# A change to a kernel

A Trainium2 kernel in raw Bass. Each change is traced through the code before it is run; then its result is given, and at the end why.

## The inputs

From the reference program:

~~~python
D_MODEL = 2048
BATCH = 1
SEQ = 512
DEPTH = 1
DEC_BATCH = 8
DEC_SEQ = 1
PAST_LEN = 4096
PAGE_SIZE = 128
GROUP_WIDTH = D_MODEL // 4
SSD_WIDTH = GROUP_WIDTH
SSD_HEAD_DIM = 64
SSD_HEADS = SSD_WIDTH // SSD_HEAD_DIM
SSD_GROUPS = 2
SSD_STATE = 64
SSD_CONV = 4
SSD_CHUNK = 128
XBC_WIDTH = SSD_WIDTH + 2 * SSD_GROUPS * SSD_STATE
S5_WIDTH = GROUP_WIDTH
S5_CH = 16
S5_GROUPS = S5_WIDTH // S5_CH
S5_STATE = 64
SC_WIDTH = GROUP_WIDTH
SC_CONV = 3
POOL_WIDTH = GROUP_WIDTH
POOL_WINDOWS = (2, 4, 8, 16)
POOL_GROUP = POOL_WIDTH // len(POOL_WINDOWS)
POOL_HIST = max(POOL_WINDOWS) - 1
N_MEM = 256
XA_HEADS = 4
XA_HEAD_DIM = D_MODEL // XA_HEADS
D_FF = 4 * D_MODEL
EPS = 1e-6
IN_SPLIT_SIZES = (SSD_WIDTH, XBC_WIDTH, SSD_HEADS, S5_WIDTH, SC_WIDTH, SC_WIDTH, SC_WIDTH, POOL_WIDTH)
IN_WIDTH = sum(IN_SPLIT_SIZES)
kernel_name = 'hymba_ssd_s5_conv_pool_step'
~~~

The reference program's inputs, by name, type and shape:

~~~text
x_prompt: float32 [1, 512, 2048]
x_sample: float32 [8, 1, 2048]
mem_prompt: float32 [1, 256, 2048]
state_ssd_conv: float32 [1, 8, 3, 768]
state_ssd: float32 [1, 8, 8, 64, 64]
state_s5_re: float32 [1, 8, 32, 64]
state_s5_im: float32 [1, 8, 32, 64]
state_sconv: float32 [1, 8, 2, 512]
state_pool: float32 [1, 8, 15, 512]
cache_mem_k: float32 [1, 8, 256, 4, 512]
cache_mem_v: float32 [1, 8, 256, 4, 512]
norm_mix_g: float32 [1, 2048]
w_in: float32 [1, 2048, 3848]
ssd_conv_w: float32 [1, 4, 768]
ssd_conv_b: float32 [1, 768]
ssd_dt_bias: float32 [1, 8]
ssd_a_log: float32 [1, 8]
ssd_d: float32 [1, 8]
s5_lam_re: float32 [1, 32, 64]
s5_lam_im: float32 [1, 32, 64]
s5_log_dt: float32 [1, 32]
s5_b_re: float32 [1, 32, 64, 16]
s5_b_im: float32 [1, 32, 64, 16]
s5_c_re: float32 [1, 32, 16, 64]
s5_c_im: float32 [1, 32, 16, 64]
s5_d: float32 [1, 512]
s5_w_glu: float32 [1, 512, 512]
s5_b_glu: float32 [1, 512]
sc_conv_w: float32 [1, 3, 512]
pool_w: float32 [1, 4, 128, 128]
pool_scale: float32 [1, 512]
mix_out_g: float32 [1, 2048]
w_out: float32 [1, 2048, 2048]
norm_xa_g: float32 [1, 2048]
norm_mem_g: float32 [1, 2048]
w_q: float32 [1, 2048, 2048]
w_k: float32 [1, 2048, 2048]
w_v: float32 [1, 2048, 2048]
w_o: float32 [1, 2048, 2048]
norm_mlp_g: float32 [1, 2048]
w_up: float32 [1, 2048, 8192]
w_down: float32 [1, 8192, 2048]
final_norm_g: float32 [2048]
~~~

## The kernel

This version passes the check below. Parts that the changes do not touch are left out, as marked.

~~~python
from contextlib import ExitStack
import numpy as np
import concourse.bass as bass
from concourse import mybir
from concourse.alu_op_type import AluOpType as ALU
F32 = mybir.dt.float32
F32R = mybir.dt.float32r
ACT = mybir.ActivationFunctionType
AX = mybir.AxisListType
P = 128
D = 2048
KT = D // P
SEQ = 512
NS = 8
TOK = SEQ + NS
HALF = TOK // 2
NMEM = 256
GW = 512
GT = GW // P
DFF = 4 * D
EPS = 1e-6
# ... lines 22 to 24 left out
NC = SEQ // CH
NST = 16
# ... lines 27 to 31 left out
C_Z, C_XBC, C_DT, C_U5, C_B, C_C, C_HV, C_POOL = 0, 512, 1280, 1288, 1800, 2312, 2824, 3336
IN_W = 3848
T_KV, T_OUT, T_Q, T_O, T_MLP = 15, 31, 39, 47, 55
# ... lines 35 to 38 left out
PI2_B = float((np.float32(2 * np.pi - PI2_A).view(np.uint32) & np.uint32(0xFFFFE000)).view(np.float32))
# ... lines 40 to 46 stand in the diff
def constants():
# ... lines 48 to 66 left out
        self.eng, self.own, self.n, self.loop_i, self.per = eng, own, {}, [], {}
    def __call__(self, ins, sem=None):
        sem = sem or self.own
        ins.then_inc(sem, 1)
        self.n[sem] = self.n.get(sem, 0) + 1
        at = self.n[sem]
        for i, per in self.loop_i:
# ... lines 74 to 78 left out
        _, per = self.loop_i.pop()
        for k, c in per.items():
            self.n[k] = self.n.get(k, 0) + c * (turns - 1)
# ... lines 82 to 87 stand in the diff
    bscr = nc.dram_tensor("bscr", [NS, 2, P], F32, kind="Internal").ap()
    dscr = nc.dram_tensor("dscr", [128], F32, kind="Internal").ap()
    yscr = nc.dram_tensor("yscr", [NS, NH, 64], F32, kind="Internal").ap()
    base = 1152
    R_H = base
    R_A = R_H + KT * TOK * 4
    R_B = R_A + 2 * KT * TOK * 4
# ... lines 95 to 97 left out
    def at(name, shape, off, dt=F32):
        return nc.alloc_sbuf_tensor_at(name, shape, dt, offset=off)
    def small(name, shape, dt=F32):
# ... lines 101 to 108 left out
    with ctx:
        def sem(name):
            return ctx.enter_context(nc.semaphore(name))
# ... lines 112 to 127 left out
        fl = at("fl", [P, KT, TOK], R_B + LO, F32R)
        raw = at("raw", [P, 2, 1024], R_W)
# ... lines 130 to 136 stand in the diff
        s5nat = at("s5nat", [NS, 2, D], R_H)
        cvnat = at("cvnat", [24, 768], R_H + 16640)
        scnat = at("scnat", [16, GW], R_H + 16640 + 3072)
        plnat = at("plnat", [NS * PH, GW], R_H + 16640 + 5120)
        memh = at("memh", [P, KT, NMEM], R_B, F32R)
        meml = at("meml", [P, KT, NMEM], R_B + 16384, F32R)
        dte = at("dte", [NH, 3, TOK], R_H + 16640)
        bnat = at("bnat", [P, 2, NST, 16], R_B)
        cnat = at("cnat", [P, 2, 4, 64], R_B + 2048)
        bexp = at("bexp", [P, 2, NST, 2, 16], R_B + 4096)
        cexp = at("cexp", [P, 2, 4, 2, 64], R_B + 8192)
# ... lines 148 to 164 stand in the diff
        xb = at("xb", [P, 6, 528], R_A + 33152)
        tb = at("tb", [P, NC, P], R_A + 33152)
# ... lines 167 to 193 left out
        hs = at("hs", [P, 32, 64], BU + 25600)
# ... lines 195 to 202 left out
        idn = small("idn", [P, P])
        ones = small("ones", [P, P])
        causal = small("causal", [P, P])
        mks = small("mks", [P, 112])
        gains = small("gains", [P, 6, KT])
# ... lines 208 to 210 left out
        c4 = small("c4", [P, 4, 4])
        dtb = small("dtb", [NH, 4])
        rB = small("rB", [P, TOK])
        ssq = small("ssq", [P, TOK])
        sqt = small("sqt", [P, TOK])
# ... lines 216 to 223 left out
        h0 = small("h0", [P, 2, NST, NS])
# ... lines 225 to 228 left out
        s5o = small("s5o", [P, 2, NS + 1, NST])
        rmem = small("rmem", [P, 8])
        s5p = small("s5p", [P, 8, NST])
# ... lines 232 to 240 left out
        aux = ctx.enter_context(nc.psum_tensor("aux", [P, 4, 512], F32))
# ... lines 242 to 245 left out
        s.pair_ev = sem("pair_ev")
# ... lines 247 to 252 left out
        s.mem_in = sem("mem_in")
        s.st_in = sem("st_in")
        s.s5_in = sem("s5_in")
# ... lines 256 to 261 left out
        s.tile_free = sem("tile_free")
# ... lines 263 to 273 left out
        s.dt_mm = sem("dt_mm")
# ... lines 275 to 282 stand in the diff
        s.mem_sq = sem("mem_sq")
        s.mem_inv = sem("mem_inv")
# ... lines 285 to 295 stand in the diff
        s.pj1 = sem("pj1")
# ... lines 297 to 320 left out
        s.dt_act = sem("dt_act")
# ... lines 322 to 329 stand in the diff
        s.sm_ev = sem("sm_ev")
# ... lines 331 to 400 left out
        pj = (s.pj0, s.pj1)
# ... lines 402 to 411 left out
        def lin_tile(b):
# ... lines 413 to 418 stand in the diff
            return C_U5 + P * t if t < 20 else P * (t - 20)
# ... lines 420 to 422 left out
        def _(sp):
# ... lines 424 to 427 left out
            sp.dma_start(xnat[0:NS, 4, :], io["x_sample"]).then_inc(x_in[0], 16)
            def load_first(pos):
# ... lines 430 to 432 left out
                slot = FIRST[pos]
# ... lines 434 to 441 left out
            def load_pair(T, w, col, k0=0, turned=0):
                load_slots(T, w, col, range(4), k0, turned)
# ... lines 444 to 446 left out
            def dma(out, in_, sm):
                sp.dma_start(out, in_).then_inc(sm, 16)
# ... lines 449 to 457 left out
            dma(mks[:], consts_ap[:, 384:496], s.cst2_in)
# ... lines 459 to 469 stand in the diff
                    for u in range(8):
# ... lines 471 to 474 left out
            def load_piece(hd, i):
# ... lines 476 to 485 left out
                src = io["cache_k" if kv == 0 else "cache_v"][b].rearrange("(m p) n -> p m n", p=P)
# ... lines 487 to 527 left out
        def _(pool):
            step = Steps(pool, s.pool_own)
            def lo_unit(T, slot):
                pool.wait_ge(s.w_hi, 4 * T + slot + 1)
                pool.tensor_tensor(wlo[:, slot, :], raw[:, slot % 2, :], whi[:, slot, :].bitcast(F32),
                                   ALU.subtract).then_inc(s.w_lo, 1)
            def lo_first(pos):
                pool.wait_ge(s.w_hi, pos + 1)
                pool.tensor_tensor(wlo[:, FIRST[pos], :], raw[:, pos % 2, :], whi[:, FIRST[pos], :].bitcast(F32),
                                   ALU.subtract).then_inc(s.w_lo, 1)
# ... lines 538 to 559 stand in the diff
            for k in range(KT):
                pool.wait_ge(s.sq_done, k + 1)
# ... lines 562 to 575 stand in the diff
        def _(act):
            step = Steps(act, s.act_own)
            def hi_units(first, last, T0=T_KV):
                for g in range(first, last):
                    slot, n = g % 4, 4 * T0 + g
                    act.wait_ge(raw_rdy[slot % 2], 16 * (n // 2 + 1))
                    act.wait_ge(s.pe_unit, n - 3)
                    act.activation(whi[:, slot, :], raw[:, slot % 2, :], ACT.Copy).then_inc(s.w_hi, 1)
# ... lines 584 to 588 left out
            def hi_slots(T, slots):
                for slot in slots:
                    act.wait_ge(raw_rdy[slot % 2], 32 * T + 16 * (slot // 2 + 1))
                    act.wait_ge(s.pe_unit, 4 * T + (slot - 3))
                    act.activation(whi[:, slot, :], raw[:, slot % 2, :], ACT.Copy).then_inc(s.w_hi, 1)
            def dma(out, in_, sm):
                act.dma_start(out, in_).then_inc(sm, 16)
# ... lines 596 to 628 left out
            for k in range(KT):
                for pos in ((0, 1), (2,), (3,))[k] if k < 3 else ():
                    hi_first(pos)
                if k == 12:
                    act.wait_ge(s.cst2_in, 96)
                    act.activation(dwh[:], dwt[:], ACT.Copy).then_inc(s.dt_hi, 1)
# ... lines 635 to 638 left out
            def root(n):
                act.wait_ge(s.inv_done, n + 1)
                act.activation(rB[:], rB[:], ACT.Sqrt).then_inc(s.r_ready, 1)
# ... lines 642 to 647 stand in the diff
            for i, g in enumerate(("s5_c_re", "s5_c_im")):
# ... lines 649 to 657 left out
            act.wait_ge(s.s5_ask, 1)
# ... lines 659 to 681 stand in the diff
                    src = stg[:, t % 2, :] if t >= 6 else (sqt[:], ssq[:])[t % 2]
                    dma(uscr[in_row(t):in_row(t) + P, :], src, pj[t % 2])
            def kv_store(b):
                act.wait_ge(s.tile_free, O_KV + b + 1)
# ... lines 686 to 692 stand in the diff
                    act.wait_ge(s.dt_ask, 1)
                    act.activation(dte[:, 1, :], dte[:, 1, :], ACT.Exp).then_inc(s.dt_act, 1)
                    act.activation(dtb[:, 2:3], dtb[:, 1:2], ACT.Exp).then_inc(s.dt_act, 1)
            for i in range(2):
                act.wait_ge(pj[i], 16 * 13)
# ... lines 698 to 979 left out
        def _(pe):
# ... lines 981 to 1012 left out
            for k in range(KT + 2):
# ... lines 1014 to 1032 left out
                if kk >= 0:
                    pe.wait_ge(s.split_lo, kk + 1)
                    for i in range(2):
                        slot = 2 * i + kk // 8
# ... lines 1037 to 1049 left out
            for kk in range(KT):
                for n, (w, m) in enumerate(((dwh, xh), (dwh, xl), (dwl, xh))):
                    for f in range(2):
                        mm = pe.matmul(aux[0:NH, f, 0:HALF], w[:, kk, :], m[:, kk, HALF * f:HALF * f + HALF],
# ... lines 1054 to 1080 stand in the diff
                    if u == 0:
                        pe.wait_ge(s.tile_free, O_KV + b - 1)
                    slot = u % 4
                    pe.wait_ge(s.w_lo, 4 * T_KV + g + 1)
# ... lines 1085 to 1179 left out
            def w_in_unit(n):
                out_unit(2 + n // 4, n // 2 % 2, n % 2, 4 + n // 2, xh, xl, None, range(KT))
# ... lines 1182 to 1197 left out
            pe.wait_ge(s.s5_ask, 4)
            pe.wait_ge(s.inv_done, 1)
# ... lines 1200 to 1229 stand in the diff
            for i in range(4):
# ... lines 1231 to 1247 left out
            for i in range(6):
                r, c0 = 32 * (i // 3), P + P * (i % 3)
                mm = pe.matmul(aux[r:r + NS, 0, c0:c0 + P], xc[:, i, SEQ:TOK], idn[:], start=True, stop=True)
# ... lines 1251 to 1257 stand in the diff
                    mm = pe.matmul(aux[:, 2 + g, P * c:P * c + P], xc[r:r + 64, 4, CH * c:CH * c + CH],
# ... lines 1259 to 1262 left out
            for j in range(4):
# ... lines 1264 to 1267 left out
                else:
# ... lines 1269 to 1276 stand in the diff
                if i >= 1:
# ... lines 1278 to 1390 left out
        def _(v):
            step = Steps(v, s.dve_own)
            def tt(out, a, b, op, sm=None):
                step(v.tensor_tensor(out, a, b, op), sm)
            def ts(out, a, s1, s2=None, op0=ALU.mult, op1=None, sm=None):
                if op1 is None:
                    step(v.tensor_scalar(out, a, s1, None, op0), sm)
                else:
                    step(v.tensor_scalar(out, a, s1, s2, op0, op1), sm)
            def stt(out, a, sc, b, op0, op1, sm=None):
                step(v.scalar_tensor_tensor(out=out, in0=a, scalar=sc, in1=b, op0=op0, op1=op1), sm)
            def cp(out, a, sm=None):
                step(v.tensor_copy(out, a), sm)
# ... lines 1404 to 1423 left out
            def evict_u(t):
                v.wait_ge(s.pe_unit, 2 * t + 2)
                if t < 4:
                    out = u5[:, t, :]
                elif t < 6:
                    out = (sqt[:], ssq[:])[t % 2]
                else:
                    if t >= 8:
                        v.wait_ge(pj[t % 2], 16 * ((t - 4) // 2))
                    out = stg[:, t % 2, :]
# ... lines 1434 to 1439 stand in the diff
            v.wait_ge(s.s5_act, 1)
# ... lines 1441 to 1446 left out
            ts(a0, a0, -ROUND, None, ALU.add)
# ... lines 1448 to 1454 stand in the diff
            tt(s5p[:, 2, :], s5p[:, 0, :], ang[:, 1, 0, :], ALU.mult)
# ... lines 1456 to 1470 left out
            v.wait_ge(s.s5_in, 64)
            fr, fi = (sm[:, i, :].unsqueeze(2).to_broadcast([P, NST, 16]) for i in (5, 6))
            br, bi = bnat[:, 0, :, :], bnat[:, 1, :, :]
# ... lines 1474 to 1486 stand in the diff
            def doubling(tabl, k0, steps):
                step(v.memset(tabl[:, 0, :, 0:1], 1.0))
                step(v.memset(tabl[:, 1, :, 0:1], 0.0))
                for k in range(steps):
                    n = 1 << k
# ... lines 1492 to 1507 stand in the diff
            cp(convS[:].rearrange("p a b -> p (a b)"), aux[:, 0, 0:144])
# ... lines 1509 to 1564 stand in the diff
# ... lines 1565 to 1571 left out
            def softplus(part):
# ... lines 1573 to 1585 left out
                if part == 3:
# ... lines 1587 to 1605 stand in the diff
            cp(sde[:, 0:8], dtw[:, 1, SEQ:TOK])
# ... lines 1607 to 1645 left out
            v.wait_ge(s.tm_tr, 1)
            src = aux[:, 0, 0:128].rearrange("p (c j h) -> p c j h", c=NC, j=4)
            for j in range(3):
# ... lines 1649 to 1656 stand in the diff
                   causal[:].unsqueeze(1).to_broadcast([P, NC, CH]), ALU.mult, s.sm_ev)
# ... lines 1658 to 1664 left out
            def pool_rows(i, w):
# ... lines 1666 to 1670 left out
                src, dst = u, a
# ... lines 1672 to 1954 left out
def kernel(**inputs):
# ... lines 1956 to 1958 left out
    arrays, io = {}, {}
    for name, shape in _IN.items():
        a = np.ascontiguousarray(inputs[name]).reshape(shape)
        arrays["in_" + name] = a
        io[_SHORT.get(name, name)] = nc.dram_tensor("in_" + name, shape, mybir.dt.from_np(a.dtype), kind="ExternalInput").ap()
# ... lines 1964 to 1969 left out
~~~

## The check

Each version is built for the chip and then run in the instruction-level simulator with its race detector on. The run must end, and the outputs must be finite and agree with the reference within bounds. A version can fail by a data race, a semaphore race, a deadlock, NaN or inf, wrong values, a read of memory that it has not written, or a refusal by the build. The simulator fills memory that was never written with NaN and refuses most reads of bytes that still belong to an earlier tile. The race detector takes semaphore waits and drains, with what follows from them, as order. Queue order serves between TensorE's matmuls and transposes, except in the row-tile case below; on another engine it does not order a compute instruction's write after an earlier compute instruction's read, whatever the distance. It also counts as data races, when nothing orders them, two engines on one PSUM bank and 32-partition quadrant, reads included; two matmuls from different row tiles of one tiling mode into one bank and quadrant; and two Pool instructions in which different Q7 cores both read or both write the same 16 partitions, the cores being counted from each operand's start partition. A wait on an engine's compute instruction covers its earlier compute instructions. Most reads of SBUF or PSUM bytes last written under another tensor's name are refused, padding included.

## Change 1, to the kernel above

~~~diff
--- before.py
+++ after.py
@@ -40,7 +40,13 @@
 PI2_C = float(2 * np.pi - PI2_A - PI2_B)
 ROUND = 12582912.0
 PI_IN = 3.1415925
-S5_AT = [8 + (11 * st + 1) // 4 for st in range(16)]
+LC = 8
+NCH = SEQ // LC
+NY, NU = NCH + 1 + NS, NCH + 1 + 2 * NS
+S5_A = [8 + 8 * f for f in range(4)]
+S5_B = [n + 2 for n in S5_A]
+S5_C = [n + 4 for n in S5_A]
+MEM_AT = [45, 47, 49, 51]
 FIRST = (0, 2, 1, 3)
 NORM_ORDER = (1, 2, 3, 0)
 OUT_ORDER = (*range(8, 16), *range(4, 8), *range(0, 4))
@@ -82,6 +88,9 @@
 class Signals:
     pass
 def build(nc, io, consts_ap, outs):
+    su = nc.dram_tensor("su", [GT, P, TOK], F32, kind="Internal").ap()
+    fpad = nc.dram_tensor("fpad", [GT, P, P + (LC - 1) * 16], F32, kind="Internal").ap()
+    ysd = nc.dram_tensor("ysd", [GT, P, TOK], F32, kind="Internal").ap()
     xscr = nc.dram_tensor("xscr", [P, KT, TOK], F32, kind="Internal").ap()
     uscr = nc.dram_tensor("uscr", [IN_W, TOK], F32, kind="Internal").ap()
     zscr = nc.dram_tensor("zscr", [NS, GW], F32, kind="Internal").ap()
@@ -130,7 +139,8 @@
         whi = at("whi", [P, 4, 1024], R_W + 8192, F32R)
         wlo = at("wlo", [P, 4, 1024], R_W + 8192 + 16384, F32R)
         xnat = at("xnat", [P, 5, D], R_B)
-        mnat = at("mnat", [P, 2, D], R_B + 40960)
+        mnat = at("mnat", [P, 2, D], R_B + 32768)
+        msq = at("msq", [P, D], R_B + 24576)
         grow = at("grow", [6 * KT, P], R_B + 57344)
         prow = at("prow", [106, P], R_B + 57344 + 512)
         pair2 = at("pair2", [20, 2], R_B + 57344 + 1024)
@@ -148,17 +158,27 @@
         sm = at("sm", [P, 24, NST], R_B + 12288)
         ang = at("ang", [P, 4, 9, NST], R_B + 12288 + 1536)
         btmp = at("btmp", [P, 2, NST, 16], R_B + 12288 + 4096)
-        bT = at("bT", [P, 2, 4, P], R_H)
-        cT = at("cT", [P, 2, 4, P], R_H + 4096)
-        elo = at("elo", [P, 2, NST, 32], R_H + 23808)
-        ehi = at("ehi", [P, 2, NST, 16], R_H + 27904)
-        etmp = at("etmp", [P, 2, NST, 16], R_H + 29952)
+        b2 = at("b2", [P, 2, NST, 16], R_B + 18432)
+        c2 = at("c2", [P, 2, NST, 16], R_B + 20480)
+        apow = at("apow", [P, 2, NST, LC + 1], R_B + 22528)
+        eb = at("eb", [P, 2, 4, LC, 16], R_B + 23808)
+        ca = at("ca", [P, 2, 4, LC + 1, 16], R_B + 27904)
+        up = at("up", [P, 2, TOK], R_B + 27904)
+        etw = at("etw", [P, 2, 4, P], R_B + 8192)
+        etmp = at("etmp", [P, NST, 32], R_B + 16128)
+        ctmp = at("ctmp", [P, 4, LC + 1, 16], R_B + 16128)
+        tw = at("tw", [P, 8, P], R_H)
+        yc = at("yc", [P, 8, NY], R_H + 4096)
+        fw = at("fw", [P, P], R_H + 6432)
+        turn = at("turn", [P, 2, NST, NCH], R_H + 23808)
         BU = R_B + 32768
-        rot = at("rot", [P, 5, SEQ], BU)
-        tab = at("tab", [P, 2, 2, SEQ], BU + 10240)
+        uc = at("uc", [P, 32, NU], BU)
+        hc = at("hc", [P, 2, 4, NY], BU + 10368)
+        rot = at("rot", [P, 3, 4, NCH], BU + 12704)
+        y5 = at("y5", [P, TOK], BU + 15776)
         stg = at("stg", [P, 2, TOK], BU + 18432)
         u5 = at("u5", [P, GT, TOK], BU + 24704)
-        ptmp = at("ptmp", [P, SEQ], BU + 22592)
+        rho = at("rho", [P, 4, NCH], BU + 22592)
         kvst = at("kvst", [P, 2, 2, 512], R_A)
         xc = at("xc", [P, 6, TOK], R_A + 8192)
         dtw = at("dtw", [NH, 6, TOK], R_A + 20672)
@@ -275,8 +295,6 @@
         s.dt_ev = sem("dt_ev")
         s.st_tr = sem("st_tr")
         s.st_ev = sem("st_ev")
-        s.s5_tr = sem("s5_tr")
-        s.s5_ev = sem("s5_ev")
         s.mem_tr = sem("mem_tr")
         s.mem_hi = sem("mem_hi")
         s.mem_lo = sem("mem_lo")
@@ -285,11 +303,15 @@
         s.mem_r = sem("mem_r")
         s.s5_act = sem("s5_act")
         s.s5_ask = sem("s5_ask")
-        s.tab_rdy = sem("tab_rdy")
-        s.s5_bu = sem("s5_bu")
-        s.s5_rot = sem("s5_rot")
-        s.s5_h = sem("s5_h")
-        s.s5_c = sem("s5_c")
+        s.s5_mm = sem("s5_mm")
+        s.s5_dv = sem("s5_dv")
+        s.s5_ac = sem("s5_ac")
+        s.su_st = sem("su_st")
+        s.uc_in = sem("uc_in")
+        s.fp_st = sem("fp_st")
+        s.tw_in = sem("tw_in")
+        s.ys_st = sem("ys_st")
+        s.y5_in = sem("y5_in")
         s.s5_y = sem("s5_y")
         s.s5_fin = sem("s5_fin")
         s.pj0 = sem("pj0")
@@ -322,8 +344,6 @@
         s.dt_done = sem("dt_done")
         s.tm_tr = sem("tm_tr")
         s.tm_ev = sem("tm_ev")
-        s.tb_tr = sem("tb_tr")
-        s.tb_ev = sem("tb_ev")
         s.xt_tr = sem("xt_tr")
         s.xt_ev = sem("xt_ev")
         s.sc_mm = sem("sc_mm")
@@ -413,6 +433,12 @@
             return lin[:, 2 * b:2 * b + 2, 0:HALF]
         def kp(w):
             return w.rearrange("(k p) n -> p k n", p=P)
+        def mm_n(f, e):
+            return 1 + 5 * f + e
+        def dv_n(f, e):
+            return 1 + 4 * f + e
+        def ac_n(f, e):
+            return 5 * f + e
         def copied(k):
             return k + 1 + (k + 1) // 4
         def in_row(t):
@@ -459,11 +485,14 @@
             dma(dwt[:], kp(io["w_in"])[:, :, C_DT:C_DT + NH], s.cst2_in)
             dma(dtb[:, 0:1], io["ssd_dt_bias"].rearrange("(h a) -> h a", a=1), s.cst2_in)
             dma(dtb[:, 1:2], io["ssd_a_log"].rearrange("(h a) -> h a", a=1), s.cst2_in)
+            with sp.Fori(1, 10) as p:
+                load_pair(p, io["w_in"], 256 * p + C_U5)
+            with sp.Fori(0, 3) as p:
+                load_pair(p + 10, io["w_in"], 256 * p)
+            sp.wait_ge(s.s5_y, 4)
             for i in range(2):
                 sp.dma_start(mnat[:, i, :], io["mem"][P * i:P * i + P, :]).then_inc(s.mem_in, 16)
-            with sp.Fori(1, 10) as p:
-                load_pair(p, io["w_in"], 256 * p + C_U5)
-            with sp.Fori(0, 5) as p:
+            with sp.Fori(3, 5) as p:
                 load_pair(p + 10, io["w_in"], 256 * p)
             for m, w in enumerate(("w_v", "w_k")):
                 with sp.Fori(0, 4) as b:
@@ -538,22 +567,6 @@
             def lo_turn(T):
                 for slot in range(4):
                     lo_unit(T, slot)
-            def table(st):
-                if st == 0:
-                    pool.wait_ge(s.s5_ev, 1)
-                    pool.wait_ge(s.mem_lo, KT)
-                if st >= 2:
-                    pool.wait_ge(s.s5_h, st - 1)
-                c, sn = (tab[:, st % 2, i, :].rearrange("p (m r) -> p m r", r=32) for i in range(2))
-                t = ptmp[:, :].rearrange("p (m r) -> p m r", r=32)
-                hc, hs = (ehi[:, i, st, :].unsqueeze(2).to_broadcast([P, 16, 32]) for i in range(2))
-                lc, ls = (elo[:, i, st, :].unsqueeze(1).to_broadcast([P, 16, 32]) for i in range(2))
-                step(pool.tensor_tensor(c, hc, lc, ALU.mult))
-                step(pool.tensor_tensor(t, hs, ls, ALU.mult))
-                step(pool.tensor_tensor(c, c, t, ALU.subtract))
-                step(pool.tensor_tensor(sn, hs, lc, ALU.mult))
-                step(pool.tensor_tensor(t, hc, ls, ALU.mult))
-                step(pool.tensor_tensor(sn, sn, t, ALU.add), s.tab_rdy)
             step(pool.memset(ssq[:], 0.0))
             lo_first(0)
             lo_first(1)
@@ -562,14 +575,8 @@
                 step(pool.tensor_tensor(ssq[:], ssq[:], sqt[:], ALU.add), s.ss_done)
                 if k < 2:
                     lo_first(2 + k)
-            for T in range(1, 4):
+            with pool.Fori(1, T_KV) as T:
                 lo_turn(T)
-            table(0)
-            table(1)
-            for n in range(8, 52):
-                lo_unit(2 + n // 4, n % 4)
-                if n - 4 in S5_AT and S5_AT.index(n - 4) + 2 < NST:
-                    table(S5_AT.index(n - 4) + 2)
             with pool.Fori(T_KV, T_END) as T:
                 lo_turn(T)
         @block.scalar
@@ -642,6 +649,23 @@
             hi_slots(1, (0,))
             root(0)
             hi_slots(1, (1, 2, 3))
+            def chunked(t):
+                return t.rearrange("p (k j) -> p k j", j=LC)
+            def turned(t):
+                return t.rearrange("p (j k) -> p k j", j=LC)
+            def lanes(t):
+                return t.rearrange("(g c) n -> c g n", c=16)
+            def turn_u(f):
+                act.wait_ge(s.tile_free, f + 1)
+                if f == 2:
+                    act.wait_ge(s.su_st, 32)
+                step(act.activation(turned(up[:, f % 2, 0:SEQ]), chunked(u5[:, f, 0:SEQ]), ACT.Copy))
+                step(act.activation(up[:, f % 2, SEQ:TOK], u5[:, f, SEQ:TOK], ACT.Copy))
+                dma(su[f], up[:, f % 2, :], s.su_st)
+            turn_u(0)
+            turn_u(1)
+            act.wait_ge(s.pair_ev, 2)
+            dma(fpad.rearrange("f p n -> p f n")[:, :, 0:112], uc[:].rearrange("p a b -> p (a b)")[:, 0:448].rearrange("p (f n) -> p f n", f=4), s.fp_st)
             act.wait_ge(s.x_tr, KT)
             for i, g in enumerate(("s5_b_re", "s5_b_im")):
                 dma(bnat[:, i, :, :], io[g].rearrange("(i h) n k -> (h n) i k", h=2), s.s5_in)
@@ -659,23 +683,77 @@
             act.activation(s5p[:, 5, :], s5p[:, 5, :], ACT.Exp).then_inc(s.s5_act, 1)
             act.wait_ge(s.s5_ask, 2)
             act.activation(s5p[:, 0, :], sm[:, 0, :], ACT.Exp).then_inc(s.s5_act, 1)
+            for i in range(3):
+                act.activation(sm[:, 10 + i, :], sm[:, 0, :], ACT.Exp, scale=float(2 << i)).then_inc(s.s5_act, 1)
             act.wait_ge(s.s5_ask, 3)
             act.activation(ang[:, 1, :, :], ang[:, 0, :, :], ACT.Sin).then_inc(s.s5_act, 1)
             act.activation(ang[:, 2, :, :], ang[:, 0, :, :], ACT.Sin, scale=0.5).then_inc(s.s5_act, 1)
             hi_turn(2)
-            act.wait_ge(s.mem_in, 32)
-            for i in range(2):
-                step(act.activation(xnat[:, 4, :], mnat[:, i, :], ACT.Square, accum_out=rmem[:, i:i + 1]), s.mem_sq)
-            act.wait_ge(s.mem_inv, 1)
-            act.activation(rmem[:, 2:4], rmem[:, 2:4], ACT.Sqrt).then_inc(s.mem_r, 1)
-            hi_slots(3, (0,))
-            act.wait_ge(s.s5_ev, 1)
-            for k in range(KT):
-                if k in (4, 8, 12):
-                    hi_slots(3, (k // 4,))
-                act.wait_ge(s.mem_tr, k + 1)
-                act.activation(memh[:, k, :], aux[:, k % 4, 0:NMEM], ACT.Copy,
-                               scale=gains[:, 3, k:k + 1]).then_inc(s.mem_hi, 1)
+            turn_u(2)
+            turn_u(3)
+            act.wait_ge(s.su_st, 64)
+            act.wait_ge(s.fp_st, 16)
+            su2 = su.rearrange("f p n -> (f p) n")
+            for i in range(LC):
+                dma(uc[16 * i:16 * i + 16, :, 0:NCH], lanes(su2)[:, :, NCH * (LC - 1 - i):NCH * (LC - i)], s.uc_in)
+            dma(uc[112:128, :, NCH + 1:NY], lanes(su2)[:, :, SEQ:TOK], s.uc_in)
+            dma(uc[0:16, :, NY:NU], lanes(su2)[:, :, SEQ:TOK], s.uc_in)
+            def s5_weights(f):
+                act.wait_ge(s.s5_mm, mm_n(f, 1))
+                for c in range(2):
+                    act.activation(etw[:, c, :, :].rearrange("p a b -> p (a b)"), aux[:, c, :], ACT.Copy).then_inc(s.s5_ac, 1)
+                act.wait_ge(s.s5_mm, mm_n(f, 2))
+                act.wait_ge(s.fp_st, 16 * (f + 1))
+                act.activation(fw[:], aux[:, 2, 0:P], ACT.Copy).then_inc(s.s5_ac, 1)
+                act.wait_ge(s.s5_ac, ac_n(f, 3))
+                dma(fpad[f][:, 112:240], fw[:], s.fp_st)
+            def s5_toeplitz(f):
+                act.wait_ge(s.fp_st, 16 * (f + 2))
+                for i in range(LC):
+                    dma(tw[16 * i:16 * i + 16, :, :], lanes(fpad[f])[:, :, 16 * i:16 * i + P], s.tw_in)
+            def s5_rows_out(f):
+                if f >= 1:
+                    act.wait_ge(s.ys_st, 144 * f)
+                for i in range(2):
+                    act.wait_ge(s.s5_mm, mm_n(f, 4 + i))
+                    act.activation(yc[:, 4 * i:4 * i + 4, :].rearrange("p a b -> p (a b)"), aux[:, 2 + i, 0:4 * NY],
+                                   ACT.Copy).then_inc(s.s5_ac, 1)
+                act.wait_ge(s.s5_ac, ac_n(f, 5))
+                for j in range(LC):
+                    dma(lanes(ysd[f])[:, :, NCH * j:NCH * j + NCH], yc[16 * j:16 * j + 16, :, 0:NCH], s.ys_st)
+                dma(lanes(ysd[f])[:, :, SEQ:TOK], yc[0:16, :, NCH + 1:NY], s.ys_st)
+            def s5_rows_in(f):
+                act.wait_ge(s.ys_st, 144 * (f + 1))
+                if f >= 1:
+                    act.wait_ge(s.s5_y, f)
+                dma(y5[:], ysd[f], s.y5_in)
+            def s5_act(n):
+                for at_, what in ((S5_A, s5_weights), ([m + 1 for m in S5_A], s5_toeplitz),
+                                  (S5_C, s5_rows_out), ([m + 1 for m in S5_C], s5_rows_in)):
+                    if n in at_:
+                        what(at_.index(n))
+            def mem_rows(g):
+                for k in range(4 * g, 4 * g + 4):
+                    act.wait_ge(s.mem_tr, k + 1)
+                    act.activation(memh[:, k, :], aux[:, k % 4, 0:NMEM], ACT.Copy,
+                                   scale=gains[:, 3, k:k + 1]).then_inc(s.mem_hi, 1)
+            def hi_s5(T):
+                for slot in range(4):
+                    n = 4 * (T - 2) + slot
+                    hi_slots(T, (slot,))
+                    s5_act(n - 3)
+                    if n == 48:
+                        act.wait_ge(s.mem_in, 32)
+                        for i in range(2):
+                            step(act.activation(msq[:], mnat[:, i, :], ACT.Square, accum_out=rmem[:, i:i + 1]), s.mem_sq)
+                        mem_rows(0)
+                    if n == 50:
+                        mem_rows(1)
+                    if n == 51:
+                        mem_rows(2)
+                        mem_rows(3)
+                        act.wait_ge(s.mem_inv, 1)
+                        act.activation(rmem[:, 2:4], rmem[:, 2:4], ACT.Sqrt).then_inc(s.mem_r, 1)
             def store_u(T):
                 for t in (2 * T, 2 * T + 1):
                     act.wait_ge(s.tile_free, t + 1)
@@ -686,7 +764,9 @@
                 dst = outs["p_mem_v" if b < 4 else "p_mem_k"].rearrange("(m p) n -> p m n", p=P)
                 dma(dst[:, :, 512 * (b % 4):512 * (b % 4) + 512], kvst[:, b % 2, :, :], kv_out[b % 2])
             for T in range(3, T_KV + 1):
-                if T > 3:
+                if T < T_KV:
+                    hi_s5(T)
+                else:
                     hi_turn(T)
                 store_u(T - 1)
                 if T == 5:
@@ -1054,27 +1134,44 @@
                                        start=(kk == 0 and n == 0), stop=(kk == KT - 1 and n == 2))
             mm.then_inc(s.dt_mm, 1)
             pair(1, 2, xh, xl)
-            def s5_in(st):
-                f, r = st // 4, 32 * (st % 4)
-                if st == 0:
-                    pe.wait_ge(s.mem_lo, KT)
-                    pe.wait_ge(s.tile_free, 4)
-                else:
-                    pe.wait_ge(s.s5_rot, st)
+            def s5_weights(f):
+                pe.wait_ge(s.s5_dv, dv_n(f, 1))
                 for c in range(2):
-                    pe.matmul(aux[:, c, :], bT[r:r + 32, c, f, :], u5[r:r + 32, f, 0:SEQ], start=True, stop=True)
-                    mm = pe.matmul(aux[:, 3, 8 * c:8 * c + 8], bT[r:r + 32, c, f, :], u5[r:r + 32, f, SEQ:TOK],
-                                   start=True, stop=True)
-                mm.then_inc(s.s5_bu, 1)
-            def s5_out(st):
-                f, r = st // 4, 32 * (st % 4)
-                pe.wait_ge(s.s5_h, st + 1)
-                for c in range(2):
-                    pe.matmul(aux[r:r + 32, 2, :], cT[:, c, f, r:r + 32], rot[:, 3 + c, :], start=(c == 0), stop=(c == 1))
-                for c in range(2):
-                    mm = pe.matmul(aux[r:r + 32, 3, 32:40], cT[:, c, f, r:r + 32], s5o[:, c, 0:NS, st],
-                                   start=(c == 0), stop=(c == 1))
-                mm.then_inc(s.s5_c, 1)
+                    for i in range(4):
+                        mm = pe.transpose(aux[:, c, P * i:P * i + P], eb[:, c, i, :, :].rearrange("p a b -> p (a b)"), idn[:])
+                mm.then_inc(s.s5_mm, 1)
+                pe.wait_ge(s.s5_dv, dv_n(f, 2))
+                if f >= 1:
+                    pe.wait_ge(s.s5_ac, ac_n(f - 1, 5))
+                for i in range(4):
+                    for c in range(2):
+                        mm = pe.matmul(aux[32 * i:32 * i + 32, 2, 0:P],
+                                       bexp[:, c, 4 * f + i, :, :].rearrange("p a b -> p (a b)"),
+                                       ca[:, c, i, 0:LC, :].rearrange("p a b -> p (a b)"), start=(c == 0), stop=(c == 1))
+                mm.then_inc(s.s5_mm, 1)
+            def s5_sums(f):
+                pe.wait_ge(s.s5_ac, ac_n(f, 2))
+                pe.wait_ge(s.uc_in, 160)
+                for i in range(4):
+                    for c in range(2):
+                        for hh in range(2):
+                            r = 64 * hh
+                            mm = pe.matmul(aux[r:r + 64, c, NU * i:NU * i + NU], etw[:, c, i, r:r + 64],
+                                           uc[:, 8 * f + 2 * i + hh, :], start=True, stop=True)
+                mm.then_inc(s.s5_mm, 1)
+            def s5_rows(f):
+                pe.wait_ge(s.s5_dv, dv_n(f, 4))
+                pe.wait_ge(s.s5_ac, ac_n(f, 3))
+                pe.wait_ge(s.tw_in, 128 * (f + 1))
+                for half in range(2):
+                    for g in range(4 * half, 4 * half + 4):
+                        i, r = g // 2, 64 * (g % 2)
+                        o = aux[:, 2 + half, NY * (g % 4):NY * (g % 4) + NY]
+                        pe.matmul(o, tw[:, g, :], uc[:, 8 * f + g, 0:NY], start=True, stop=False)
+                        for c in range(2):
+                            mm = pe.matmul(o, ca[r:r + 64, c, i, 1:LC + 1, :].rearrange("p a b -> p (a b)"),
+                                           hc[r:r + 64, c, i, :], start=False, stop=(c == 1))
+                    mm.then_inc(s.s5_mm, 1)
             def kv_units(first, last):
                 for g in range(first, last):
                     b, u = g // 8, g % 8
@@ -1200,30 +1297,23 @@
             pe.wait_ge(s.st_ev, 1)
             for c in range(2):
                 for f in range(4):
-                    pe.transpose(aux[:, 2 + c, P * f:P * f + P],
-                                 bexp[:, c, 4 * f:4 * f + 4, :, :].rearrange("p a b c -> p (a b c)"), idn[:])
                     mm = pe.transpose(aux[:, c, P * f:P * f + P], cexp[:, c, f, :, :].rearrange("p a b -> p (a b)"), idn[:])
-            mm.then_inc(s.s5_tr, 1)
-            pe.wait_ge(s.mem_in, 32)
-            pe.wait_ge(s.s5_ev, 1)
-            for k in range(KT):
-                if k >= 4:
-                    pe.wait_ge(s.mem_lo, k - 3)
-                for i in range(2):
-                    mm = pe.transpose(aux[:, k % 4, P * i:P * i + P], mnat[:, i, P * k:P * k + P], idn[:])
-                mm.then_inc(s.mem_tr, 1)
-                if k % 4 == 3:
-                    w_in_unit(4 + k // 4)
-            for n in range(8, 52):
-                if n in S5_AT:
-                    st = S5_AT.index(n)
-                    if st > 0:
-                        s5_out(st - 1)
-                        if st % 4 == 0:
-                            pe.wait_ge(s.s5_y, st // 4)
-                    s5_in(st)
+            mm.then_inc(s.s5_mm, 1)
+            def mem_turn(g):
+                if g == 0:
+                    pe.wait_ge(s.mem_in, 32)
+                for k in range(4 * g, 4 * g + 4):
+                    if k >= 4:
+                        pe.wait_ge(s.mem_lo, k - 3)
+                    for i in range(2):
+                        mm = pe.transpose(aux[:, k % 4, P * i:P * i + P], mnat[:, i, P * k:P * k + P], idn[:])
+                    mm.then_inc(s.mem_tr, 1)
+            for n in range(4, 52):
+                for at_, what in ((S5_A, s5_weights), (S5_B, s5_sums), (S5_C, s5_rows), (MEM_AT, mem_turn)):
+                    if n in at_:
+                        what(at_.index(n))
                 w_in_unit(n)
-            s5_out(NST - 1)
+            pe.wait_ge(s.mem_lo, KT)
             kv_units(0, 6)
             pe.wait_ge(s.glu_act, 4)
             pe.wait_ge(s.glu_in, 16)
@@ -1251,7 +1341,7 @@
             mm.then_inc(s.tm_tr, 1)
             for c in range(NC):
                 mm = pe.transpose(aux[:, 1, P * c:P * c + P], xc[:, 4, CH * c:CH * c + CH], idn[:])
-            mm.then_inc(s.tb_tr, 1)
+            mm.then_inc(s.tm_tr, 1)
             for g in range(2):
                 r = 64 * g
                 for c in range(NC):
@@ -1269,8 +1359,7 @@
                     pe.wait_ge(s.ea_act, j - 1)
                 pe.matmul(aux[:, 2 + j % 2, :], selG[:, j, :], dtw[:, 3, 0:SEQ], start=True, stop=True).then_inc(s.ea_mm, 1)
             kv_units(17, 20)
-            pe.wait_ge(s.tm_ev, 2)
-            pe.wait_ge(s.tb_ev, 1)
+            pe.wait_ge(s.tm_ev, 3)
             pe.wait_ge(s.pl_in, 16)
             for i in range(4):
                 pe.wait_ge(s.mx_pool, i + 1)
@@ -1434,6 +1523,8 @@
                 tt(halves(out), lin_tile(t % 2), halves(rB[:]), ALU.mult, s.tile_free)
             evict_u(0)
             evict_u(1)
+            step(v.memset(uc[:].rearrange("p a b -> p (a b)"), 0.0), s.pair_ev)
+            step(v.memset(hc[:].rearrange("p a b c -> p (a b c)"), 0.0))
             v.wait_ge(s.cst2_in, 96)
             v.wait_ge(s.par_ev, 7)
             step(v.tensor_copy(sm[:, 23, :], s5p[:, 5, :]), s.s5_ask)
@@ -1448,7 +1539,7 @@
             for c in (PI2_A, PI2_B, PI2_C):
                 stt(a3, a0, -c, a3, ALU.mult, ALU.add)
             ts(a0, a3, PI_IN, -PI_IN, ALU.min, ALU.max, s.s5_ask)
-            v.wait_ge(s.s5_act, 4)
+            v.wait_ge(s.s5_act, 7)
             tt(ang[:, 2, :, :], ang[:, 2, :, :], ang[:, 2, :, :], ALU.mult)
             ts(ang[:, 2, :, :], ang[:, 2, :, :], -2.0, 1.0, ALU.mult, ALU.add)
             tt(s5p[:, 1, :], s5p[:, 0, :], ang[:, 2, 0, :], ALU.mult)
@@ -1474,13 +1565,12 @@
             for (x1, x2, op), out in (((fr, fi, ALU.subtract), 0), ((fi, fr, ALU.add), 1)):
                 tt(btmp[:, 0, :, :], br, x1, ALU.mult)
                 tt(btmp[:, 1, :, :], bi, x2, ALU.mult)
-                tt(btmp[:, 0, :, :], btmp[:, 0, :, :], btmp[:, 1, :, :], op)
+                tt(b2[:, out, :, :], btmp[:, 0, :, :], btmp[:, 1, :, :], op)
                 for hh in range(2):
-                    ts(bexp[:, out, :, hh, :], btmp[:, 0, :, :], mks[:, 2 + hh:3 + hh])
+                    ts(bexp[:, out, :, hh, :], b2[:, out, :, :], mks[:, 2 + hh:3 + hh])
             for c in range(2):
-                for hh in range(2):
-                    ts(cexp[:, c, :, hh, :], cnat[:, c, :, :], mks[:, hh:hh + 1], -1.0 if c else 1.0,
-                       ALU.mult, ALU.mult, s.s5_ask if (c, hh) == (1, 1) else None)
+                ts(cexp[:, c, :, :, :], cnat[:, c, :, :].unsqueeze(2).to_broadcast([P, 4, 2, 64]), -1.0 if c else 1.0,
+                   sm=s.s5_ask if c else None)
             evict_u(3)
             v.wait_ge(s.dt_mm, 1)
             tt(halves(dtr[:]), aux[0:NH, 0:2, 0:HALF], halves(rB[0:NH, :]), ALU.mult, s.dt_ev)
@@ -1492,16 +1582,36 @@
                     c = ang[:, 2, k0 + k, :].unsqueeze(2).to_broadcast([P, NST, n])
                     sn = ang[:, 1, k0 + k, :].unsqueeze(2).to_broadcast([P, NST, n])
                     r, i = tabl[:, 0, :, 0:n], tabl[:, 1, :, 0:n]
-                    t = etmp[:, 0, :, 0:n]
+                    t = etmp[:, :, 0:n]
                     tt(tabl[:, 0, :, n:2 * n], r, c, ALU.mult)
                     tt(t, i, sn, ALU.mult)
                     tt(tabl[:, 0, :, n:2 * n], tabl[:, 0, :, n:2 * n], t, ALU.subtract)
                     tt(tabl[:, 1, :, n:2 * n], r, sn, ALU.mult)
                     tt(t, i, c, ALU.mult)
                     tt(tabl[:, 1, :, n:2 * n], tabl[:, 1, :, n:2 * n], t, ALU.add)
+            step(v.memset(apow[:, 0, :, 0:1], 1.0))
+            step(v.memset(apow[:, 1, :, 0:1], 0.0))
+            for i in range(2):
+                cp(apow[:, i, :, 1], s5p[:, 1 + i, :])
+            for k in range(3):
+                for i in range(2):
+                    tt(sm[:, 13 + 2 * k + i, :], sm[:, 10 + k, :], ang[:, 2 - i, k + 1, :], ALU.mult)
+            for k in range(2):
+                n = 2 << k
+                pr_, pi_ = (sm[:, 13 + 2 * k + i, :].unsqueeze(2).to_broadcast([P, NST, n]) for i in range(2))
+                r, i = apow[:, 0, :, 0:n], apow[:, 1, :, 0:n]
+                t = etmp[:, :, 0:n]
+                tt(apow[:, 0, :, n:2 * n], r, pr_, ALU.mult)
+                tt(t, i, pi_, ALU.mult)
+                tt(apow[:, 0, :, n:2 * n], apow[:, 0, :, n:2 * n], t, ALU.subtract)
+                tt(apow[:, 1, :, n:2 * n], r, pi_, ALU.mult)
+                tt(t, i, pr_, ALU.mult)
+                tt(apow[:, 1, :, n:2 * n], apow[:, 1, :, n:2 * n], t, ALU.add)
+            for i in range(2):
+                cp(apow[:, i, :, LC], sm[:, 17 + i, :])
+            cp(s5p[:, 6, :], sm[:, 12, :])
             v.wait_ge(s.xs_st, 16)
-            doubling(elo, 0, 5)
-            doubling(ehi, 5, 4)
+            doubling(turn, 3, 6)
             evict_u(4)
             evict_u(5)
             v.wait_ge(s.st_tr, 1)
@@ -1509,56 +1619,87 @@
             cp(scS[:].rearrange("p a b -> p (a b)"), aux[:, 0, 144:208])
             cp(plS[:].rearrange("p a b -> p (a b)"), aux[:, 0, 208:240])
             cp(h0[:].rearrange("p c a b -> p (c a b)"), aux[:, 1, 0:256], s.st_ev)
-            v.wait_ge(s.s5_tr, 1)
-            cp(bT[:].rearrange("p c a b -> p c (a b)"), aux[:, 2:4, :])
-            cp(cT[:].rearrange("p c a b -> p c (a b)"), aux[:, 0:2, :], s.s5_ev)
-            v.wait_ge(s.mem_sq, 2)
-            ts(rmem[:, 2:4], rmem[:, 0:2], 1.0 / D, EPS, ALU.mult, ALU.add)
-            step(v.reciprocal(rmem[:, 2:4], rmem[:, 2:4]), s.mem_inv)
-            for k in range(KT):
-                v.wait_ge(s.mem_hi, k + 1)
-                stt(meml[:, k, :], aux[:, k % 4, 0:NMEM], gains[:, 3, k:k + 1], memh[:, k, :].bitcast(F32),
-                    ALU.mult, ALU.subtract, s.mem_lo)
-            v.wait_ge(s.mem_r, 1)
-            evict_u(6)
-            evict_u(7)
-            def s5_states(st):
-                c, sn = tab[:, st % 2, 0, :], tab[:, st % 2, 1, :]
-                vr, vi, t, hr, hi = (rot[:, i, :] for i in (0, 1, 2, 3, 4))
-                bur, bui = aux[:, 0, :], aux[:, 1, :]
-                v.wait_ge(s.s5_bu, st + 1)
-                v.wait_ge(s.tab_rdy, st + 1)
-                tt(vr, bur, c, ALU.mult)
-                tt(t, bui, sn, ALU.mult)
+            v.wait_ge(s.s5_mm, 1)
+            for hh in range(2):
+                r = slice(64 * hh, 64 * hh + 64)
+                src = aux[r, 0:2, :].rearrange("p c (i h k) -> p c i h k", h=2, k=16)[:, :, :, hh, :]
+                cp(c2[r, :, :, :], src, s.s5_dv if hh else None)
+            so = s5o[:, :, 0:NS, :].rearrange("p c b i -> p c i b")
+            sa, st_ = (s5p[:, 1 + i, :].unsqueeze(2).to_broadcast([P, NST, NS]) for i in range(2))
+            t = etmp[:, :, 0:NS]
+            tt(so[:, 0], h0[:, 0, :, :], sa, ALU.mult)
+            tt(t, h0[:, 1, :, :], st_, ALU.mult)
+            tt(so[:, 0], so[:, 0], t, ALU.subtract)
+            tt(so[:, 1], h0[:, 0, :, :], st_, ALU.mult)
+            tt(t, h0[:, 1, :, :], sa, ALU.mult)
+            tt(so[:, 1], so[:, 1], t, ALU.add)
+            def product(out, x, z, shape, m, signs, sm):
+                (xr, xi), (zr, zi) = x, z
+                o0, o1 = out
+                tt(o0, xr, zr, ALU.mult)
+                tt(m, xi, zi, ALU.mult)
+                tt(o0, o0, m, signs[0])
+                tt(o1, xr, zi, ALU.mult)
+                tt(m, xi, zr, ALU.mult)
+                tt(o1, m, o1, signs[1], sm)
+            def s5_weights(f):
+                w = slice(4 * f, 4 * f + 4)
+                if f >= 1:
+                    v.wait_ge(s.s5_mm, mm_n(f - 1, 5))
+                a = [apow[:, i, w, 0:LC].unsqueeze(3).to_broadcast([P, 4, LC, 16]) for i in range(2)]
+                b = [b2[:, i, w, :].unsqueeze(2).to_broadcast([P, 4, LC, 16]) for i in range(2)]
+                product((eb[:, 0], eb[:, 1]), a, b, None, ctmp[:, :, 0:LC, :], (ALU.subtract, ALU.add), s.s5_dv)
+                if f == 0:
+                    v.wait_ge(s.su_st, 64)
+                a = [apow[:, i, w, :].unsqueeze(3).to_broadcast([P, 4, LC + 1, 16]) for i in range(2)]
+                c = [c2[:, i, w, :].unsqueeze(2).to_broadcast([P, 4, LC + 1, 16]) for i in range(2)]
+                product((ca[:, 0], ca[:, 1]), c, a, None, ctmp[:], (ALU.add, ALU.subtract), s.s5_dv)
+            def s5_states(f):
+                w = slice(4 * f, 4 * f + 4)
+                c, sn = turn[:, 0, w, :], turn[:, 1, w, :]
+                vr, vi, t = (rot[:, i, :, :] for i in range(3))
+                cp(rho[:], s5p[:, 6, w].unsqueeze(2).to_broadcast([P, 4, NCH]))
+                step(v.memset(rho[:, :, 0:1], 0.0))
+                v.wait_ge(s.s5_mm, mm_n(f, 3))
+                bank = aux[:, 0:2, 0:4 * NU].rearrange("p c (i n) -> p c i n", i=4)
+                br, bi = bank[:, 0, :, 0:NCH], bank[:, 1, :, 0:NCH]
+                tt(vr, br, c, ALU.mult)
+                tt(t, bi, sn, ALU.mult)
                 tt(vr, vr, t, ALU.add)
-                tt(vi, bui, c, ALU.mult)
-                tt(t, bur, sn, ALU.mult)
+                tt(vi, bi, c, ALU.mult)
+                tt(t, br, sn, ALU.mult)
                 tt(vi, vi, t, ALU.subtract)
-                a_r, a_i = s5p[:, 1, st:st + 1], s5p[:, 2, st:st + 1]
-                so = s5o[:, :, :, st]
-                stt(so[:, 0, 0:NS], h0[:, 0, st, :], a_r, aux[:, 3, 0:NS], ALU.mult, ALU.add)
-                stt(so[:, 1, 0:NS], h0[:, 1, st, :], a_r, aux[:, 3, NS:2 * NS], ALU.mult, ALU.add, s.s5_rot)
-                ts(t[:, 0:NS], h0[:, 1, st, :], a_i)
-                tt(so[:, 0, 0:NS], so[:, 0, 0:NS], t[:, 0:NS], ALU.subtract)
-                stt(so[:, 1, 0:NS], h0[:, 0, st, :], a_i, so[:, 1, 0:NS], ALU.mult, ALU.add)
-                rho = s5p[:, 0, st:st + 1].to_broadcast([P, SEQ])
-                step(v.tensor_tensor_scan(vr, rho, vr, 0.0, ALU.mult, ALU.add))
-                step(v.tensor_tensor_scan(vi, rho, vi, 0.0, ALU.mult, ALU.add))
-                if st >= 1:
-                    v.wait_ge(s.s5_c, st)
+                o = so[:, :, w, :]
+                tt(o, bank[:, :, :, NY:NU], o, ALU.add, s.s5_dv)
+                for x in (vr, vi):
+                    x = x.rearrange("p a b -> p (a b)")
+                    step(v.tensor_tensor_scan(x, rho[:].rearrange("p a b -> p (a b)"), x, 0.0, ALU.mult, ALU.add))
+                hr, hi = hc[:, 0, :, 1:NCH + 1], hc[:, 1, :, 1:NCH + 1]
                 tt(hr, vr, c, ALU.mult)
                 tt(t, vi, sn, ALU.mult)
                 tt(hr, hr, t, ALU.subtract)
                 tt(hi, vr, sn, ALU.mult)
                 tt(t, vi, c, ALU.mult)
                 tt(hi, hi, t, ALU.add)
-                cp(so[:, 0, NS:NS + 1], hr[:, SEQ - 1:SEQ])
-                cp(so[:, 1, NS:NS + 1], hi[:, SEQ - 1:SEQ], s.s5_h)
+                cp(s5o[:, :, NS, w], hc[:, :, :, NCH])
+                for i in range(2):
+                    cp(hc[:, i, :, NCH + 1:NY], h0[:, i, w, :], s.s5_dv if i else None)
             def s5_y(f):
-                v.wait_ge(s.s5_c, 4 * f + 4)
-                stt(y[:, 4 + f, 0:SEQ], u5[:, f, 0:SEQ], c4[:, 1, f:f + 1], aux[:, 2, :], ALU.mult, ALU.add)
-                stt(y[:, 4 + f, SEQ:TOK], u5[:, f, SEQ:TOK], c4[:, 1, f:f + 1], aux[:, 3, 32:40],
+                v.wait_ge(s.y5_in, 16 * f + 16)
+                jk, kj = "p (j k) -> p k j", "p (k j) -> p k j"
+                stt(y[:, 4 + f, 0:SEQ].rearrange(kj, j=LC), u5[:, f, 0:SEQ].rearrange(kj, j=LC), c4[:, 1, f:f + 1],
+                    y5[:, 0:SEQ].rearrange(jk, j=LC), ALU.mult, ALU.add)
+                stt(y[:, 4 + f, SEQ:TOK], u5[:, f, SEQ:TOK], c4[:, 1, f:f + 1], y5[:, SEQ:TOK],
                     ALU.mult, ALU.add, s.s5_y)
+            def mem_rows(g):
+                if g == 0:
+                    v.wait_ge(s.mem_sq, 2)
+                    ts(rmem[:, 2:4], rmem[:, 0:2], 1.0 / D, EPS, ALU.mult, ALU.add)
+                    step(v.reciprocal(rmem[:, 2:4], rmem[:, 2:4]), s.mem_inv)
+                for k in range(4 * g, 4 * g + 4):
+                    v.wait_ge(s.mem_hi, k + 1)
+                    stt(meml[:, k, :], aux[:, k % 4, 0:NMEM], gains[:, 3, k:k + 1], memh[:, k, :].bitcast(F32),
+                        ALU.mult, ALU.subtract, s.mem_lo)
             def evict_kv(b):
                 v.wait_ge(s.pe_unit, 4 * (T_KV + 2 * b) + 8)
                 if b >= 2:
@@ -1587,19 +1728,24 @@
                     tt(dt, dt, z, ALU.mult)
                     ts(dtr[:], dtr[:], 0.0, None, ALU.max)
                     stt(dtr[:], dt, 2.0, dtr[:], ALU.mult, ALU.add)
-            for n in range(8, 52):
-                if n in S5_AT:
-                    st = S5_AT.index(n)
-                    if st > 0 and st % 4 == 0:
-                        s5_y(st // 4 - 1)
-                    s5_states(st)
+            s5_weights(0)
+            for n in range(4, 52):
+                if n in S5_B:
+                    s5_states(S5_B.index(n))
+                if n - 1 in S5_C[0:3]:
+                    s5_weights(S5_C.index(n - 1) + 1)
+                if n - 3 in S5_C:
+                    s5_y(S5_C.index(n - 3))
+                if n - 1 in MEM_AT:
+                    mem_rows(MEM_AT.index(n - 1))
                 if n % 2 == 1:
                     evict_u(4 + n // 2)
                 if n == 11:
                     soft_ask()
                 if n in (20, 24, 28, 32):
                     softplus(n // 4 - 5)
-            s5_y(3)
+            mem_rows(3)
+            v.wait_ge(s.mem_r, 1)
             step(v.memset(smx[:, 15:16], 0.0), s.s5_fin)
             ts(dtb[:, 2:3], dtb[:, 2:3], -1.0)
             ts(dtw[:, 1, :], dtr[:], dtb[:, 2:3])
@@ -1649,8 +1795,8 @@
                 ts(tm[:, j, :, :], src[:, :, j, :], -1.0 if j == 2 else 1.0, sm=s.tm_ev if j == 2 else None)
             cp(xrow[0:NS, :], aux[0:NS, 0, P:512])
             cp(xrow[32:32 + NS, :], aux[32:32 + NS, 0, P:512], s.tm_ev)
-            v.wait_ge(s.tb_tr, 1)
-            cp(tb[:].rearrange("p a b -> p (a b)"), aux[:, 1, :], s.tb_ev)
+            v.wait_ge(s.tm_tr, 2)
+            cp(tb[:].rearrange("p a b -> p (a b)"), aux[:, 1, :], s.tm_ev)
             for g in range(2):
                 v.wait_ge(s.sc_mm, g + 1)
                 tt(smk[:, g, :, :], aux[:, 2 + g, :].rearrange("p (a b) -> p a b", a=NC),
~~~

### Trace

1. The diff in order.
 - Constants: LC 8, NCH 64, NY 73, NU 81; stage slots S5_A = 8,16,24,32, S5_B = A+2, S5_C = A+4, MEM_AT = 45,47,49,51.
 - DRAM: su, fpad, ysd.
 - SBUF: mnat moves to R_B+32768; msq, b2, c2, apow, eb, ca, up, etw, ctmp, tw, yc, fw, turn, uc, hc, y5 and rho are new.
 - Semaphores: s5_mm, s5_dv, s5_ac and the DMA ones; tb_tr and tb_ev merge into tm_tr and tm_ev.
 - SP: the mnat loads move behind `sp.wait_ge(s.s5_y, 4)`, between turns 12 and 13.
 - Pool: the tables are gone, turns run in a loop.
 - ACT: turn_u, uc loads, s5_act, mem_rows inside hi_s5.
 - PE: weights, sums, rows and mem_turn in n = 4..51, banks 0 to 3.
 - DVE: powers ahead of the loop; chunk states, s5_y and mem_rows in the same n loop, with mem_rows(3) behind it.

2. Layout. From BU, uc takes 32·81·4 = 10368 bytes, hc 2336 (to 12704), rot 3072 (to 15776), y5 2080 (to 17856), and stg starts at 18432. In R_B, apow ends at 23680, eb is 23808..27904 and ca ends at 32512. mnat covers BU..BU+16384, over uc, hc, rot and part of y5. Does a reader remain? s5_y 4 follows y5_in, which follows the last rows and their stores. This overlap closes.

3. Semaphore numbering. s5_mm starts at 1 with the cexp transposes, then takes five per f, so `mm_n(f, e) = 1 + 5f + e` holds. s5_dv has one, then eb, ca, the sample add and hc: four per f. s5_ac gets etw twice, fw once, yc twice: five. uc_in gets 8+1+1 DMAs = 160; ys_st 9·16 = 144 per f; tw_in 128 per f. s5_act is 1+1+3+2 = 7. All agree.

4. Arithmetic. uc row block i holds step 7−i, and eb carries A^i, which suits the chunk sum. tw columns start at 16i in fpad behind 112 zeros, so lag = j+i−7, as needed. Samples sit in block 7 for the output and block 0 for the sum. The scan uses exp(8·) with zero at each group's first column. The zero columns of uc and hc are memset before use. No value fault is found in the printed lines; the use of sm slots 10 to 12 in left-out lines is not judged.

5. First S5 turn, is there a circular wait? At n=8 PE waits for DVE's s5_weights(0), which runs before the DVE loop. ACT runs s5_weights(0) at its n=11; hi there waits pe_unit 16, met when PE finished n=7. PE n=10 needs ac 2, available. DVE evict_u(8) at n=9 waits pj[0] 32, the stores of tiles 4 and 6; tile 6 is stored by ACT after n=11, whose only PE needs are the n=8 matmuls. rows(0) at PE n=12 needs tw_in 128, issued at ACT n=12, where hi waits pe_unit 17 (n=8 done). ACT's rows_out runs at n=15 and rows_in at n=16; DVE's s5_y(0) at n=15 is served. No cycle here.

6. Middle turn f=1. PE n=16 needs DVE s5_weights(1) from n=13, and tile 12 needs tile_free 11, evict_u(10) at the same n. evict_u(10) needs tile 8 stored after ACT n=15, which needs PE n=12 only. Progress continues. For f=3, s5_y(3) at DVE n=39 needs ACT n=40, whose raw data belong to turn 12, loaded before SP's wait. That wait closes as well.

7. Memory turns, g=0 and g=1. PE n=45 writes k=0..3. ACT at n=48 squares and runs mem_rows(0); hi(48) needs units up to n=44. DVE n=45 evict_u(26) waits pj[0] 16·11 = 176, with tile 24 the eleventh even store; ACT issues it in store_u(12) after n=47, before n=48. DVE n=46 gives mem_lo 1..4. PE n=47 writes k=4..7, ACT n=50 converts them, and DVE n=48 gives mem_lo 5..8. Both pass.

8. Memory turns g=2 and g=3. PE n=49 writes k=8..11 once mem_lo 5..8 stand. ACT at n=51 does `mem_rows(2)`, reaching mem_hi 12, then directly `mem_rows(3)`, which begins with `act.wait_ge(s.mem_tr, k + 1)` at 13. That transpose is in PE's mem_turn(3) at n=51, behind `pe.wait_ge(s.mem_lo, k - 3)` = 9 for k=12. mem_lo 9 comes from DVE mem_rows(2) at n=50. Can DVE reach n=50?

9. DVE n=49 first runs `evict_u(4 + n // 2)` = evict_u(28). Its line `v.wait_ge(pj[t % 2], 16 * ((t - 4) // 2))` asks pj[0] ≥ 16·12 = 192. Even tiles stored are 4, 6, ..., 26 for twelve increments of 16, so tile 26 must be stored. The later total `16 * 13` for tiles 4..29 confirms the count. Tile 26 is stored by store_u(13), called as `store_u(T - 1)` at T=14, after hi_s5(14) has ended. hi_s5(14) covers n = 48..51 and so includes the mem_rows(3) of step 8.

10. Does another path break the loop? Before that call ACT has issued stores only to tile 25, so pj[0] rests at 16·11 = 176. DVE stands at evict_u(28) and mem_lo at 8. PE can finish n=49 and n=50 at most (tile 29 needs only tile_free 28, met at DVE n=47), then stands at n=51 for mem_lo 9. ACT stands for mem_tr 13. Cycle: ACT → PE → DVE → ACT, with no schedule or DMA timing in it.

11. Remaining place: tm_tr reaches 2 and tm_ev 3 in order from PE and DVE, which is consistent.

12. Weighing. The uc/mnat overlap, the semaphore counts and the chunk algebra hold. The wait cycle in the last memory group is met on every schedule, before any output can be complete. The forecast is a deadlock.

Verdict before the run: it deadlocks (chance of passing: 4 in 100).

### Result

The version failed with a data race.

~~~text
PsumBankConflict: PSUM bank conflict (core 0): PE WRITE(aux) and the earlier PE WRITE(aux) both use PSUM bank 6, partitions 0-31, and nothing orders them: the earlier instruction is PE instruction #1229 and engine PE is only synchronized with PE instructions through #1130. PSUM collision: two Tensor Engine matmuls from different row tiles (stationary operands at SBUF partitions 0 and 64, tiling mode 64x128) write the same PSUM bank quadrant (partitions 0-127 and 0-127) without ordering. The PE array runs different row tiles of one tiling mode concurrently; on trn2 this is NRT error 1004 (PSUM_COLLISION) at 4 or more fp32 columns per matmul and silently wrong sums at 1-2 columns.
Prior Instruction I-4132 :  PE Matmult out=[dt.float32@aux_set+1024:[[2048, 128], [1, 73]]] in=[dt.float32@hc_102_set+292:[[584, 64], [1, 73]], dt.float32@ca_92_set+592:[[1152, 64], [1, 128]]] start_tensor_calc=False stop_tensor_calc=True tile_size=(64, 128) tile_position=(0, 0) 
Current Instruction I-4134 :  PE Matmult out=[dt.float32@aux_set+1097:[[2048, 128], [1, 73]]] in=[dt.float32@hc_102_set+37376:[[584, 64], [1, 73]], dt.float32@ca_92_set+73744:[[1152, 64], [1, 128]]] start_tensor_calc=False stop_tensor_calc=False tile_size=(64, 128) tile_position=(64, 0) 
~~~

## Trying a fix

The message names two writes into bank 6, both over 128 partitions. I-4132 is group 0's c=1 matmul in `s5_rows`, with stationary `ca` at partition 0; I-4134 is group 1's c=0, with `ca` at partition 64. `r = 64 * (g % 2)` alternates row tiles, while `o = aux[:, 2 + half, ...]` keeps four neighbouring groups in one bank. No wait separates them, and queue order does not serve across row tiles. A repair must give each row tile its own bank: even groups bank 2, odd groups bank 3, with ACT's `yc` copy interleaved to match. This needs no extra wait. Steps 8 to 10 also hold: ACT's `mem_rows(3)` precedes `store_u(13)`, which `evict_u(28)` awaits. That later deadlock is mended by moving the call behind the store.

~~~diff
--- before.py
+++ after.py
@@ -717,5 +717,6 @@
                 for i in range(2):
                     act.wait_ge(s.s5_mm, mm_n(f, 4 + i))
-                    act.activation(yc[:, 4 * i:4 * i + 4, :].rearrange("p a b -> p (a b)"), aux[:, 2 + i, 0:4 * NY],
+                    act.activation(yc[:].rearrange("p (a h) n -> p h a n", h=2)[:, i, :, :],
+                                   aux[:, 2 + i, 0:4 * NY].rearrange("p (a n) -> p a n", a=4),
                                    ACT.Copy).then_inc(s.s5_ac, 1)
                 act.wait_ge(s.s5_ac, ac_n(f, 5))
@@ -752,5 +753,4 @@
                     if n == 51:
                         mem_rows(2)
-                        mem_rows(3)
                         act.wait_ge(s.mem_inv, 1)
                         act.activation(rmem[:, 2:4], rmem[:, 2:4], ACT.Sqrt).then_inc(s.mem_r, 1)
@@ -770,4 +770,6 @@
                     hi_turn(T)
                 store_u(T - 1)
+                if T == T_KV - 1:
+                    mem_rows(3)
                 if T == 5:
                     act.wait_ge(s.dt_ask, 1)
@@ -1165,7 +1167,7 @@
                 pe.wait_ge(s.tw_in, 128 * (f + 1))
                 for half in range(2):
-                    for g in range(4 * half, 4 * half + 4):
-                        i, r = g // 2, 64 * (g % 2)
-                        o = aux[:, 2 + half, NY * (g % 4):NY * (g % 4) + NY]
+                    for g in range(half, 8, 2):
+                        i, r = g // 2, 64 * half
+                        o = aux[:, 2 + half, NY * i:NY * i + NY]
                         pe.matmul(o, tw[:, g, :], uc[:, 8 * f + g, 0:NY], start=True, stop=False)
                         for c in range(2):
~~~

Bank 2 now receives only row tile 0 and bank 3 only row tile 64, each still four groups of 73 columns, so counts and space stay unchanged and `yc` keeps group order for the stores. With tile 26 stored first, `evict_u(28)` passes, mem_lo reaches 12 and the last transposes run. The risk is a further fault behind the early stop, in the output rows, the overlaid memory buffers or the left-out lines; passing is more likely than not. Chance of passing: 72 in 100.

The patched version passed the check.

The pass confirms that the bank split and `yc` interleave restore order and values. No run tested the moved `mem_rows(3)` alone, so the deadlock rests on the recount; the patched version was not run on a chip. The split cures the row-tile conflict without an added wait, and PE may still write bank 3 while ACT copies bank 2. Separate banks were not the only repair, as the try has it: a wait on the earlier tile's completion would also order the writes. Nor does each bank receive matmuls of one row tile only: both also receive the full-height `tw` matmuls, which are of another tiling mode; the split separates the 64-row ones. The move gives up converting the last memory group before tiles 26 and 27 are stored.

## Why change 1 failed

The rule comes from the stated check, and the Trainium skill's page "PSUM — Partial Sum Buffer" agrees: matmuls from different row tiles of one tiling mode may not write one bank and quadrant unordered. Before the change, `s5_in` also rotated row tiles, but `pe.wait_ge(s.s5_rot, st)` stood between one turn and the next. The new loop alternates tiles inside a single turn.

The page gives error 1004 at 4 or more columns; these matmuls have 73. For two such matmuls with nothing between them, harm on a chip is therefore likely. However, a full-height `tw` matmul stands between opposite tiles, and the page measures no such spacing (not run).

The trace in hindsight. No numbered step tested `s5_rows` for row tiles. Step 1 only listed "rows and mem_turn in n = 4..51, banks 0 to 3", and step 5 treated rows(0) at n=12 as waits alone. Program order on PE was silently taken to be enough. Reading `r = 64 * (g % 2)` beside a bank fixed by `half`, with the stated exception for row tiles, would have shown the conflict at the first f.

Steps 8 to 10 recount correctly. That cycle looks real in the failing version (not run past the race), but it lies at n=49 to 51, far after rows(0). Step 12 therefore ranked it first wrongly. The patched version does not have it: `store_u(13)` stores tile 26 before `mem_rows(3)` waits for the last transposes.

To carry over. When matmuls of one tiling mode with a contraction shorter than 128 rows, such as 64 or 32, change their start partition, list row tile, bank and quadrant for each output, because PE queue order does not cover different row tiles. Two from different row tiles that share a bank and quadrant need a wait or an explicit drain between them, or separate banks. Then rank faults by where each is first met.
